# A change to a kernel

A Trainium2 kernel in raw Bass. Each change is traced through the code before it is run; then its result is given, and at the end why.

## The inputs

From the reference program:

~~~python
D_MODEL = 1024
BATCH = 1
SEQ = 1024
DEPTH = 1
PLE_DIM = 256
D_MIX = D_MODEL
GLA_WIDTH = D_MIX // 2
GDN_WIDTH = D_MIX - GLA_WIDTH
GLA_HEADS = 4
GLA_DV = GLA_WIDTH // GLA_HEADS
GLA_DK = GLA_DV // 2
GLA_GATE_RANK = 16
GLA_GATE_NORM = 16.0
GDN_HEADS = 4
GDN_DK = GDN_WIDTH // GDN_HEADS
GDN_DV = GDN_WIDTH // GDN_HEADS
GDN_QKV = 2 * GDN_HEADS * GDN_DK + GDN_HEADS * GDN_DV
CONV_WIDTH = 4
CHUNK = 64
N_EXPERTS = 32
TOP_K = 4
D_FF = D_MODEL
SWIGLU_LIMIT = 7.0
SWIGLU_ALPHA = 1.702
MOE_BLOCK = 128
EPS = 1e-6
IN_SPLITS = (GLA_HEADS * GLA_DK, GLA_HEADS * GLA_DK, GLA_WIDTH, GLA_WIDTH, GLA_GATE_RANK,
             GDN_QKV, GDN_WIDTH, GDN_HEADS, GDN_HEADS)
D_IN = 2 * GLA_HEADS * GLA_DK + 2 * GLA_WIDTH + GLA_GATE_RANK + GDN_QKV + GDN_WIDTH + 2 * GDN_HEADS
kernel_name = 'hybrid_gla_gdn_moe_ple_block'
_drawn_inputs = setup_inputs
def setup_inputs(seed: int = 0) -> dict:
    key = jax.random.key(seed)
    ks = jax.random.split(key, 24)
    f32 = jnp.float32
    def nrm(k, shape, scale):
        return jax.random.normal(k, shape, f32) * scale
    def gain(k, shape):
        return 1.0 + 0.02 * jax.random.normal(k, shape, f32)
    dt = jnp.exp(jax.random.uniform(ks[9], (DEPTH, GDN_HEADS), f32, math.log(1e-3), math.log(1e-1)))
    return {
        'x': nrm(ks[0], (BATCH, SEQ, D_MODEL), 1.0),
        'p': nrm(ks[1], (DEPTH, BATCH, SEQ, PLE_DIM), 1.0),
        'g_mix': gain(ks[2], (DEPTH, D_MODEL)),
        'w_in': nrm(ks[3], (DEPTH, D_MODEL, D_IN), D_MODEL ** -0.5),
        'w_gla_gate': nrm(ks[4], (DEPTH, GLA_GATE_RANK, GLA_HEADS * GLA_DK), GLA_GATE_RANK ** -0.5),
        'b_gla_gate': nrm(ks[5], (DEPTH, GLA_HEADS * GLA_DK), 0.1),
        'g_gla_out': gain(ks[6], (DEPTH, GLA_DV)),
        'w_conv': nrm(ks[7], (DEPTH, CONV_WIDTH, GDN_QKV), CONV_WIDTH ** -0.5),
        'gdn_a_log': jnp.log(jax.random.uniform(ks[8], (DEPTH, GDN_HEADS), f32, 1.0, 16.0)),
        'gdn_dt_bias': dt + jnp.log(-jnp.expm1(-dt)),
        'g_gdn_out': gain(ks[10], (DEPTH, GDN_DV)),
        'w_out': nrm(ks[11], (DEPTH, D_MIX, D_MODEL), D_MIX ** -0.5),
        'g_moe': gain(ks[12], (DEPTH, D_MODEL)),
        'w_router': nrm(ks[13], (DEPTH, D_MODEL, N_EXPERTS), D_MODEL ** -0.5),
        'b_router': nrm(ks[14], (DEPTH, N_EXPERTS), 0.01),
        'w_gate_up': nrm(ks[15], (DEPTH, N_EXPERTS, D_MODEL, 2 * D_FF), D_MODEL ** -0.5),
        'b_gate_up': nrm(ks[16], (DEPTH, N_EXPERTS, 2 * D_FF), 0.01),
        'w_down': nrm(ks[17], (DEPTH, N_EXPERTS, D_FF, D_MODEL), D_FF ** -0.5),
        'b_down': nrm(ks[18], (DEPTH, N_EXPERTS, D_MODEL), 0.01),
        'g_ple_in': gain(ks[19], (DEPTH, D_MODEL)),
        'w_ple_gate': nrm(ks[20], (DEPTH, D_MODEL, D_MODEL), D_MODEL ** -0.5),
        'w_ple_proj': nrm(ks[21], (DEPTH, PLE_DIM, D_MODEL), PLE_DIM ** -0.5),
        'g_ple_post': gain(ks[22], (DEPTH, D_MODEL)),
        'g_final': gain(ks[23], (D_MODEL,)),
    }
def setup_inputs(seed=0):
    import zlib
    import numpy as np
    out = dict(_drawn_inputs(seed))
    spreads = {}
    factors = {'b_gate_up': 8.0,
     'b_down': 8.0,
     'g_ple_in': 21.683,
     'g_ple_post': 21.101,
     'g_final': 8.476}
    for name, (base, spread) in spreads.items():
        noise = np.random.default_rng([zlib.crc32(name.encode()), seed]).standard_normal(out[name].shape)
        drawn = base * np.exp(spread * noise) if base else spread * noise
        out[name] = jnp.asarray(drawn.astype(out[name].dtype))
    for name, factor in factors.items():
        out[name] = (out[name] * factor).astype(out[name].dtype)
    return out
~~~

## The kernel

This version passes the check below. Parts that the changes do not touch are left out, as marked.

~~~python
from contextlib import ExitStack, contextmanager
import numpy as np
import concourse.bass as bass
from concourse import mybir
F32 = mybir.dt.float32
F32R = mybir.dt.float32r
BF16 = mybir.dt.bfloat16
I32 = mybir.dt.int32
U32 = mybir.dt.uint32
ALU = mybir.AluOpType
ACT = mybir.ActivationFunctionType
AX = mybir.AxisListType
P = 128
T, D = 1024, 1024
NT, KT = T // P, D // P
C = 64
NC = T // C
NH = 4
GK = 64
# ... lines 20 to 22 left out
HALF = 512
C_GQK, C_GV, C_GR, C_GLR, C_QKV, C_DZ, C_DAB = 0, 512, 1024, 1536, 1552, 3088, 3600
NQKV = 12
TAPS = 4
CAP = 192
# ... lines 28 to 31 left out
NARROW = sum(ranks for columns, ranks in PASSES if columns > P)
LEVELS = 6
K_ID, K_TRI, K_CHUNK, K_HALF, K_STRICT, K_ONES, K_LEVEL = 0, 128, 256, 384, 640, 768, 896
# ... lines 35 to 43 left out
    same = (i[:, None] // C) == (i[None, :] // C)
# ... lines 45 to 66 left out
    def sem(name):
        sems.append(nc.alloc_semaphore(name=f"{stage}_{name}"))
        return sems[-1]
# ... lines 70 to 78 left out
def project(nc, g, sem):
# ... lines 80 to 82 left out
    BANKS, RING_W = 4, 3
# ... lines 84 to 86 left out
    with ExitStack() as ph:
        def sb(name, shape, dt=F32):
            return ph.enter_context(nc.sbuf_tensor(name, shape, dt))
# ... lines 90 to 97 left out
        ps = ph.enter_context(nc.psum_tensor("project_psum", [P, 8, HALF], F32))
# ... lines 99 to 114 left out
        ident = g.k[:, K_ID:K_ID + P]
# ... lines 116 to 125 left out
        rows = [work[:, i, 0:HALF] for i in range(2)]
# ... lines 127 to 132 left out
        def _(sp):
# ... lines 134 to 144 left out
            with nc.allow_non_contiguous_dma(reason="the columns that the turns need come first"):
                sp.dma_start(ident, g.consts[:, K_ID:K_ID + P]).then_inc(ident_in, 16)
# ... lines 147 to 156 left out
            sp.dma_start(g.heads[:, 0, :], g.gdn_a_log.rearrange("a h -> (a h)").partition_broadcast(P)).then_inc(heads_in, 16)
            sp.dma_start(g.heads[:, 1, :], g.gdn_dt_bias.rearrange("a h -> (a h)").partition_broadcast(P)).then_inc(heads_in, 16)
# ... lines 159 to 165 left out
        def _(pool):
            pool.memset(g.gqkT[:, 0, 0:P + HALF], 0.0).then_inc(blank, 1)
            for n, u in enumerate(BACK):
# ... lines 169 to 176 left out
                with nc.allow_non_contiguous_dma(reason="the 128 columns of one head"):
                    pool.dma_start(dst.rearrange("(t p) d -> p t d", p=P)[:, 4 * h:4 * h + 4, j * P:(j + 1) * P],
                                   rows[n % 2].rearrange("p (t c) -> p t c", t=4)).then_inc(rows_out[n % 2], 16)
# ... lines 180 to 182 left out
        def _(pe):
# ... lines 184 to 193 left out
            def unit(u):
                i, h = UNITS[u]
                bank, cols = 2 + u % BANKS, slice(h * HALF, (h + 1) * HALF)
# ... lines 197 to 268 left out
        def _(act):
# ... lines 270 to 274 left out
            def keep_hi(t):
                for q in range(2):
                    act.wait_ge(turned, 2 * t + q + 1)
                    act.copy(n_hi[:, 4 * q:4 * q + 4, t * P:(t + 1) * P], ps[:, turn_bank(t, q), :].rearrange("p (k c) -> p k c", k=4)).then_inc(n_hi_done, 1)
            def split(i):
# ... lines 280 to 282 left out
                act.copy(w_hi[:, i % RING_W], w[:, i % 2]).then_inc(w_hi_done, 1)
# ... lines 284 to 299 left out
            def l2_square(j):
# ... lines 301 to 304 left out
                act.activation(sq[j % 2], g.qkvT[:, j, :], ACT.Square).then_inc(sq_done, 1)
# ... lines 306 to 319 left out
            def keep_back(n):
# ... lines 321 to 323 left out
                if n < 2 * NH:
                    if n >= 2:
                        act.wait_ge(rows_out[n % 2], 16 * (n // 2))
                    act.copy(rows[n % 2], ps[:, 6 + n % 2, :]).then_inc(gv_kept, 1)
# ... lines 328 to 340 left out
            def head_softplus():
# ... lines 342 to 346 left out
                act.activation(g.heads[:, 0, :], g.heads[:, 0, :], ACT.Exp).then_inc(head_soft, 1)
# ... lines 348 to 354 left out
            for u, (i, h) in enumerate(UNITS):
# ... lines 356 to 362 left out
                elif kind == "small":
                    act.copy(glrT[:, cols], src[0:40, :]).then_inc(emptied, 1)
                elif kind == "qkv":
# ... lines 366 to 370 left out
                    act.copy(raw[j % 2][:, 3 + h * HALF:3 + (h + 1) * HALF], src).then_inc(emptied, 1)
# ... lines 372 to 379 left out
                    if h == 0 and j == 4:
                        act.wait_ge(dab_turned, 1)
                        act.copy(g.dab[:], ps[:, 7, 0:8 * NT].rearrange("p (t c) -> p t c", t=NT)).then_inc(dab_kept, 1)
                else:
# ... lines 384 to 388 left out
                    act.copy(across[:, n % 2], src).then_inc(emptied, 1)
# ... lines 390 to 405 left out
        def _(dve):
            dve.memset(g.eps[:], EPS).then_inc(g.setup_done, 1)
            def keep_lo(t):
                for q in range(2):
                    ks, cols = slice(4 * q, 4 * q + 4), slice(t * P, (t + 1) * P)
                    dve.wait_ge(n_hi_done, 2 * t + q + 1)
                    dve.tensor_tensor(n_lo[:, ks, cols], ps[:, turn_bank(t, q), :].rearrange("p (k c) -> p k c", k=4), n_hi[:, ks, cols].bitcast(F32),
                                      ALU.subtract).then_inc(norm_ready, 1)
            def split(i):
                dve.wait_ge(w_hi_done, i + 1)
                dve.tensor_tensor(w_lo[:, i % RING_W], w[:, i % 2], w_hi[:, i % RING_W].bitcast(F32), ALU.subtract).then_inc(w_lo_done, 1)
# ... lines 417 to 440 left out
            def gate_running_sums():
                for p in range(2):
# ... lines 443 to 446 left out
                    dve.tensor_tensor(g.b[:, p, :], g.b[:, p, :], soft[p], ALU.subtract).then_inc(logs, 1)
# ... lines 448 to 450 left out
                dve.memset(starts.rearrange("p (c i) -> p c i", i=C)[:, :, 0:1], 0.0).then_inc(reset_done, 1)
# ... lines 452 to 454 left out
            def head_y_of():
                dve.wait_ge(heads_in, 32)
                dve.wait_ge(dab_kept, 1)
                dve.tensor_tensor(g.small[:, Y], g.dab[:, :, 0:NH], g.heads[:, 1:2, :].to_broadcast([P, NT, NH]), ALU.add).then_inc(head_y, 1)
# ... lines 459 to 464 left out
            def head_keep():
# ... lines 466 to 468 left out
                dve.tensor_tensor(g.small[:, KDS].rearrange("p t h -> p (t h)"), ps[:, 7, 96:128], g.small[:, BN].rearrange("p t h -> p (t h)"),
                                  ALU.subtract).then_inc(head_kept, 1)
# ... lines 471 to 478 left out
            for j in range(NQKV):
# ... lines 480 to 493 left out
                dve.tensor_tensor(g.qkvT[:, j, :], acc[j % 2], sg, ALU.mult).then_inc(silu_done, 1)
# ... lines 495 to 502 left out
            def gate_product(m):
# ... lines 504 to 506 left out
                dve.tensor_tensor(rows[n % 2], ps[:, 6 + n % 2, :], gsig[n % 2], ALU.mult).then_inc(gate_kept, 1)
# ... lines 508 to 522 left out
    cols = [small if kind == "small" else w_in[0, :, first[kind] + j * P:first[kind] + (j + 1) * P] for kind, j in IN_PIECES]
    return np.ascontiguousarray(np.concatenate(cols, axis=1).reshape(KT, P, -1, P).transpose(2, 1, 0, 3).reshape(-1, P, D))
def gla(nc, g, sem):
    STEPS = [("diag", p) for p in range(2)] + [(l, p) for l in range(LEVELS) for p in range(2)]
    with ExitStack() as ph:
        def sb(name, shape, dt=F32):
            return ph.enter_context(nc.sbuf_tensor(name, shape, dt))
        b = g.b
        A = sb("gla_scores", [P, NH, NT, C])
        cut = sb("gla_level_masks", [P, 1 + LEVELS, C])
# ... lines 533 to 537 left out
        S = sb("gla_states", [P, 2, NC, P])
# ... lines 539 to 541 left out
        on = sb("gla_out_normed", [P, 2, HALF])
        ps = ph.enter_context(nc.psum_tensor("gla_psum", [P, 8, HALF], F32))
# ... lines 544 to 546 left out
        masks_done, q_dist, k_dist = sem("level_masks"), sem("q_distance"), sem("k_distance")
# ... lines 548 to 551 left out
        ident = g.k[:, K_ID:K_ID + P]
# ... lines 553 to 570 left out
        def _(pool):
            pool.memset(A[:], 0.0).then_inc(zeroed, 1)
            pool.memset(K[:], 0.0).then_inc(zeroed, 1)
            def k_distance(n):
# ... lines 575 to 578 left out
                pool.tensor_tensor(halves(dist[:, n % 2, :], level)[0], middle(level, p), halves(b[:, p, :], level)[0], ALU.subtract).then_inc(k_dist, 1)
# ... lines 580 to 595 left out
        def _(pe):
            for n, (level, p) in enumerate(STEPS):
# ... lines 598 to 602 left out
                for parity in range(2):
                    rows = slice(GK * parity, GK * (parity + 1))
# ... lines 605 to 614 left out
            for q in range(4):
                p, half = q // 2, q % 2
                pe.wait_ge(kd_done, p + 1)
                pe.wait_ge(kept, 2 * len(STEPS) - 2 * (1 - p))
# ... lines 619 to 623 left out
            def update(c):
                t, r = c // 2, c % 2
                rows = slice(C * r, C * (r + 1))
# ... lines 627 to 636 left out
            def output(t):
# ... lines 638 to 644 left out
                bank = 4 + t % 2
                for h in range(NH):
                    for r in range(2):
                        rows = slice(C * r, C * (r + 1))
                        pe.matmul(ps[rows, bank, h * P:(h + 1) * P], A[rows, h, t, :], g.gv[rows, t, h * P:(h + 1) * P],
                                  start=(h == 0), stop=False, skip_group_check=True)
                    for r in range(2):
                        mm = pe.matmul(ps[C * r:C * (r + 1), bank, h * P:(h + 1) * P], qe[:, h, t * P + C * r:t * P + C * (r + 1)],
                                       S[:, h // 2, 2 * t + r, :], start=False, stop=(h == NH - 1), skip_group_check=True)
                mm.then_inc(out_done, 1)
            def turn_out(t):
# ... lines 656 to 658 left out
                for h in range(NH):
                    mm = pe.transpose(ps[:, 6 + t % 2, h * P:(h + 1) * P], on[:, t % 2, h * P:(h + 1) * P], ident)
# ... lines 661 to 672 left out
        def _(act):
            act.activation(dec[:], b[:].rearrange("p a (c i) -> p a c i", i=C)[:, :, :, C - 1], ACT.Exp, scale=1.0 / 16).then_inc(chunk_exp, 1)
            for n in range(2, len(STEPS)):
# ... lines 676 to 681 left out
            act.wait_ge(q_done, len(STEPS) - 2)
            act.wait_ge(k_done, len(STEPS) - 2)
            for p in range(2):
                act.activation(dist[:, p, :], b[:, p, :], ACT.Exp, scale=1.0 / 16).then_inc(chunk_exp, 1)
            for q in range(4):
                p, half = q // 2, q % 2
                act.wait_ge(k_turned, q + 1)
                act.copy(kdn[:, 4 * half:4 * half + 4, p * P:(p + 1) * P], ps[:, q, :].rearrange("p (t c) -> p t c", t=4)).then_inc(k_natural, 1)
# ... lines 690 to 704 left out
        def _(dve):
            def q_distance(n):
                level, p = STEPS[n]
# ... lines 708 to 710 left out
                dve.tensor_tensor(halves(dist[:, n % 2, :], level)[1], halves(b[:, p, :], level)[1], middle(level, p), ALU.subtract).then_inc(q_dist, 1)
            def q_level(n):
                level, p = STEPS[n]
# ... lines 714 to 718 left out
            def keep(n):
                level, p = STEPS[n]
                mask = cut[:, 0 if level == "diag" else 1 + level, :]
                for parity in range(2):
                    dve.wait_ge(score_done, 2 * n + parity + 1)
                    dve.copy_predicated(A[:, 2 * p + parity], mask.bitcast(I32).unsqueeze(1).to_broadcast([P, NT, C]),
# ... lines 725 to 727 left out
            for r in range(2):
                rows, cols = slice(C * r, C * (r + 1)), slice(C * r, C * (r + 1))
                dve.tensor_copy(cut[rows, 0, :], g.k[rows, K_ID:K_ID + P][:, cols]).then_inc(masks_done, 1)
                dve.tensor_copy(cut[rows, 1:, :], g.k[rows, K_LEVEL:K_LEVEL + LEVELS * P].rearrange("p (l c) -> p l c", c=P)[:, :, cols]).then_inc(masks_done, 1)
            dve.memset(Q[:], 0.0).then_inc(zeroed, 1)
            dve.wait_ge(masks_done, 4)
            dve.wait_ge(zeroed, 3)
            def last_distance(p):
                v = b[:, p, :].rearrange("p (a i) -> p a i", i=C)
                dve.wait_ge(score_done, 2 * len(STEPS) - 2 * (1 - p))
                dve.tensor_tensor(Q[:, p, :].rearrange("p (a i) -> p a i", i=C), v[:, :, C - 1:C].to_broadcast([P, NC, C]), v,
                                  ALU.subtract).then_inc(last_dist, 1)
            for n in range(len(STEPS)):
                keep(n)
                if n + 2 < len(STEPS):
                    q_level(n + 2)
                if n + 4 < len(STEPS):
                    q_distance(n + 4)
                if n + 2 >= len(STEPS):
                    last_distance(n + 2 - len(STEPS))
# ... lines 748 to 750 left out
            for p in range(2):
                dve.wait_ge(chunk_exp, 4 + p)
                dve.wait_ge(rest_zeroed, 2)
                for e in range(2):
                    rows = slice(GK * e, GK * (e + 1))
                    dve.tensor_tensor(qe[rows, 2 * p + e, :], g.gqkT[rows, p, :], dist[rows, p, :], ALU.mult).then_inc(qe_done, 1)
# ... lines 757 to 763 left out
            def norm(t):
# ... lines 765 to 770 left out
                for h in range(NH):
                    cols = slice(h * P, (h + 1) * P)
# ... lines 773 to 775 left out
                state(c)
            for t in range(NT):
                norm(t)
                for c in (2 * t + 4, 2 * t + 5):
                    if c < NC - 1:
                        state(c)
def delta(nc, g, sem):
# ... lines 783 to 793 stand in the diff
        small, decS = g.small, g.decS
# ... lines 795 to 810 stand in the diff
        sol_done, w_kept, u_kept = sem("sol_done"), sem("w_kept"), sem("u_kept")
        s_zero, ws_done, delta_done, upd_done, s_decayed, s_done = (sem(n) for n in (
            "state_zero", "ws_done", "delta", "update", "state_decayed", "state"))
        out_done, squares, roots, inverses, normed, o_turned, o_kept = (sem(n) for n in (
            "out", "out_squares", "out_roots", "out_inverse", "out_normed", "out_turned", "out_kept"))
        ROWS, BROW, KK, QK, KN, VN, TURN = 0, 1, 2, 3, 4, 5, 6
        STEPS = [(l, t) for l in range(1, LEVELS) for t in range(NT)]
        NORM_GATE, NORM_ON = [4, 5], [2, 3]
# ... lines 819 to 825 stand in the diff
                sp.dma_start(tmp[:, NORM_GATE[t % 2], :], g.gates_dram[1].rearrange("(t p) d -> t p d", p=P)[t]).then_inc(gate_in[t % 2], 16)
# ... lines 827 to 851 stand in the diff
                    pool.wait_ge(s_zero, 1)
                else:
                    pool.wait_ge(s_done, c)
                pool.tensor_tensor(heads(S[:, (c + 1) % 2, :]), heads(S[:, c % 2, :]), over(decS[:, r, t, :]), ALU.mult).then_inc(s_decayed, 1)
        @block.tensor
        def _(pe):
            def mm4(bank, lhs, rhs, **kw):
# ... lines 859 to 864 stand in the diff
                cols = slice(t * P, (t + 1) * P)
                pe.wait_ge(scaled, 2 * t + 1)
                if t >= 1:
                    pe.wait_ge(row_exp, t)
                    pe.wait_ge(apart, NH * t)
# ... lines 870 to 876 stand in the diff
                if t >= 1:
                    pe.wait_ge(nat_done, 2 * NH * t)
                    pe.wait_ge(v_done, NH * t)
                for bank, at in ((KN, NH), (VN, 2 * NH)):
                    for h in range(NH):
                        mm = pe.transpose(ps[:, bank, h * P:(h + 1) * P], g.qkvT[:, at + h, cols], ident)
                    mm.then_inc(kv_turned, 1)
            for t in range(NT):
# ... lines 885 to 893 stand in the diff
            for s in range(N + 2):
                if s < N:
                    l, t = STEPS[s]
                    pe.wait_ge(cut, s + 1)
                    if s < NT:
                        pe.wait_ge(first_kept, t + 1)
                    else:
# ... lines 901 to 923 stand in the diff
                    pe.wait_ge(z_used, N)
# ... lines 925 to 934 stand in the diff
                    pe.wait_ge(o_kept, t)
                for h in range(NH):
                    mm = pe.transpose(ps[:, 6, h * P:(h + 1) * P], part(tmp[:, NORM_ON[t % 2], :], h), ident)
                mm.then_inc(o_turned, 1)
            for c in range(NC):
                t, r = c // 2, c % 2
                rows = slice(C * r, C * (r + 1))
# ... lines 942 to 948 stand in the diff
                    pe.wait_ge(s_done, c)
                if c >= 2:
                    pe.wait_ge(delta_done, c - 1)
                state = S[:, c % 2, :]
                for h in range(NH):
                    mm = pe.matmul(ps[rows, c % 2, h * P:(h + 1) * P], wT[:, t, h * P + C * r:h * P + C * (r + 1)], part(state, h),
                                   start=True, stop=True)
# ... lines 956 to 958 left out
                for h in range(NH):
                    mm = pe.matmul(ps[rows, 4 + t % 2, h * P:(h + 1) * P], g.qkvT[:, h, cols], part(state, h),
                                   start=(h == 0), stop=False, skip_group_check=True)
                pe.wait_ge(delta_done, c + 1)
                if c < NC - 1:
                    if c >= 2:
                        pe.wait_ge(s_done, c - 1)
                    for h in range(NH):
                        mm = pe.matmul(ps[:, 2 + c % 2, h * P:(h + 1) * P], g.qkvT[rows, NH + h, t * P:(t + 1) * P],
                                       tmp[rows, t % 2, h * P:(h + 1) * P], start=True, stop=True)
# ... lines 969 to 971 left out
                if r == 1:
                    pe.wait_ge(masked, NT)
                    for h in range(NH):
                        mm = pe.matmul(ps[:, 4 + t % 2, h * P:(h + 1) * P], part(aqk[:, t, :], h), part(tmp[:, t % 2, :], h),
# ... lines 976 to 980 left out
        def _(act):
            for t in range(NT):
# ... lines 983 to 985 left out
                act.activation(tmp[:, 2 + t % 2, :], ps[:, ROWS, :], ACT.Exp).then_inc(row_exp, 1)
                act.wait_ge(apart, NH * (t + 1))
                act.activation(E_[:, t, :], E_[:, t, :], ACT.Exp).then_inc(pair_exp, 1)
                act.wait_ge(kv_turned, 2 * t + 1)
                for h in range(NH):
                    act.activation(bk[:, t, h * P:(h + 1) * P], ps[:, KN, h * P:(h + 1) * P], ACT.Copy,
                                   scale=small[:, BKE, t, h:h + 1]).then_inc(nat_done, 1)
                    act.activation(g.qkvT[:, NH + h, t * P:(t + 1) * P], ps[:, KN, h * P:(h + 1) * P], ACT.Copy,
                                   scale=small[:, KDS, t, h:h + 1]).then_inc(nat_done, 1)
                act.wait_ge(kv_turned, 2 * t + 2)
                for h in range(NH):
                    act.activation(g.qkvT[:, 2 * NH + h, t * P:(t + 1) * P], ps[:, VN, h * P:(h + 1) * P], ACT.Copy,
# ... lines 998 to 1018 stand in the diff
            for t in range(NT):
                act.wait_ge(out_done, t + 1)
                for h in range(NH):
                    act.activation(bk[:, 0, h * P:(h + 1) * P], ps[:, 4 + t % 2, h * P:(h + 1) * P], ACT.Square,
                                   accum_out=stat[:, 0, t, h:h + 1]).then_inc(squares, 1)
                act.wait_ge(squares, NH * (t + 1))
                act.activation(stat[:, 1, t, :], stat[:, 0, t, :], ACT.Sqrt, scale=1.0 / P, bias=g.eps[:, 0:1]).then_inc(roots, 1)
# ... lines 1026 to 1029 left out
        def _(dve):
            def scale(t):
                for slot, what, by in ((0, tri, GN), (1, ident, BETA)):
                    if t >= 1:
                        dve.wait_ge(rows_done, 2 * t - 1 + slot)
                    dve.tensor_tensor(heads(tmp[:, slot, :]), what.unsqueeze(1).to_broadcast([P, NH, P]), over(small[:, by, t, :]),
                                      ALU.mult).then_inc(scaled, 1)
            scale(0)
            for t in range(NT):
                cols = slice(t * P, (t + 1) * P)
                dve.wait_ge(row_exp, t + 1)
                for h in range(NH):
                    dve.tensor_scalar(E_[:, t, h * P:(h + 1) * P], ps[:, ROWS, h * P:(h + 1) * P], small[:, BN, t, h:h + 1], 0.0,
                                      ALU.subtract, ALU.min).then_inc(apart, 1)
                if t + 1 < NT:
                    scale(t + 1)
                dve.wait_ge(kq_done, 2 * t + 2)
                dve.wait_ge(row_exp, t + 1)
                dve.tensor_tensor(g.qkvT[:, 0:NH, cols], g.qkvT[:, 0:NH, cols], heads(tmp[:, 2 + t % 2, :]), ALU.mult).then_inc(qd_done, 1)
                dve.wait_ge(pair_exp, t + 1)
# ... lines 1050 to 1064 stand in the diff
            def norm_out(t):
                dve.wait_ge(roots, t + 1)
                dve.reciprocal(stat[:, 1, t, :], stat[:, 1, t, :]).then_inc(inverses, 1)
                dve.wait_ge(inverses, t + 1)
                dve.wait_ge(gate_in[t % 2], 16 * (t // 2 + 1))
                if t >= 2:
                    dve.wait_ge(o_turned, t - 1)
                for h in range(NH):
                    cols = slice(h * P, (h + 1) * P)
                    dve.scalar_tensor_tensor(out=tmp[:, NORM_ON[t % 2], cols], in0=ps[:, 4 + t % 2, cols], scalar=stat[:, 1, t, h:h + 1],
                                             in1=tmp[:, NORM_GATE[t % 2], cols], op0=ALU.mult, op1=ALU.mult).then_inc(normed, 1)
            dve.wait_ge(u_kept, NT)
            dve.wait_ge(s_zero, 1)
            for c in range(NC):
                t, r = c // 2, c % 2
                rows = slice(C * r, C * (r + 1))
# ... lines 1081 to 1083 left out
                dve.tensor_tensor(tmp[rows, t % 2, :], u[rows, t, :], ps[rows, c % 2, :], ALU.subtract).then_inc(delta_done, 1)
# ... lines 1085 to 1091 left out
def route(nc, g, sem):
    with ExitStack() as ph:
        def sb(name, shape, dt=F32):
            return ph.enter_context(nc.sbuf_tensor("rt_" + name, shape, dt))
# ... lines 1096 to 1102 left out
        rows = xnT[:, 0:6]
# ... lines 1104 to 1111 left out
        ps = ph.enter_context(nc.psum_tensor("rt_psum", [P, 8, HALF], F32))
        ident = g.k[:, K_ID:K_ID + P]
# ... lines 1114 to 1126 left out
        def _(sp):
            for i, s in enumerate(w_out_in):
# ... lines 1129 to 1134 left out
            sp.dma_start(rows[:, 0:4], g.b_gate_up.rearrange("a e (j c) -> (a e j) c", c=P).rearrange("(q r) c -> r q c", r=P)).then_inc(rows_in, 16)
            sp.dma_start(rows[:, 4:6], g.b_down.rearrange("a e (j c) -> (a e j) c", c=P).rearrange("(q r) c -> r q c", r=P)).then_inc(rows_in, 16)
# ... lines 1137 to 1150 left out
        def _(pe):
            def turn_biases():
                pe.wait_ge(rows_in, 32)
                for q in range(6):
                    mm = pe.transpose(ps[:, 6 + q // 4, (q % 4) * P:(q % 4 + 1) * P], rows[:, q], ident)
# ... lines 1156 to 1167 left out
            def turn_tile(t):
# ... lines 1169 to 1171 left out
                for q in range(2):
                    for i in range(4):
                        mm = pe.transpose(ps[:, 4 + q, i * P:(i + 1) * P], xn[:, t % 2, (4 * q + i) * P:(4 * q + i + 1) * P], ident)
# ... lines 1175 to 1210 left out
        def _(act):
            def keep_turned(t):
                for q in range(2):
# ... lines 1214 to 1216 left out
                    act.copy(xnT[:, 4 * q:4 * q + 4, :], ps[:, 4 + q, :].rearrange("p (k c) -> p k c", k=4)).then_inc(kept, 1)
# ... lines 1218 to 1292 left out
class Experts:
    GATE_UP = [(0, 1), (2, 3)]
    DOWN = (4, 5)
    TURN, LIST = 6, 7
    def __init__(self, nc, g, sem, ph):
        self.nc, self.g = nc, g
        def sb(name, shape, dt=F32):
            return ph.enter_context(nc.sbuf_tensor("ex_" + name, shape, dt))
# ... lines 1301 to 1325 left out
        self.ps = ph.enter_context(nc.psum_tensor("ex_psum", [P, 8, HALF], F32))
# ... lines 1327 to 1348 left out
        self.ident = g.k[:, K_ID:K_ID + P]
    def dve_find(self, dve, x, e):
        dve.wait_ge(self.list_summed, x)
        dve.tensor_tensor(self.mark[:], self.g.k[:, K_IOTA:K_IOTA + CAP].unsqueeze(1).to_broadcast([P, NT, CAP]),
                          self.g.place[:, :, bass.ds(e, 1)].to_broadcast([P, NT, CAP]), ALU.is_equal).then_inc(self.marked, 1)
    def gather(self, pool, x, fill, narrow=False):
# ... lines 1355 to 1360 left out
        for rows, index, n in ((self.rows_a[:], self.list_a, 0), (self.rows_b[0:CAP - P, :], self.list_b, 1)):
            pool.indirect_dma_start(out=rows, out_offset=None, in_=self.g.xn_dram,
                                    in_offset=bass.IndirectOffsetOnAxis(ap=index[:, 0:1], axis=0)).then_inc(self.rows_in[n], 16)
    def pe_list(self, pe, x, narrow=False):
        pe.wait_ge(self.marked, x + 1)
        pe.wait_ge(self.listed, 2 * x)
        for width, lo, at in ((P, 0, 0),) if narrow else ((P, 0, 0), (CAP - P, P, 2)):
# ... lines 1368 to 1371 left out
    def dve_list(self, dve, x, narrow=False, skipped=0):
# ... lines 1373 to 1380 left out
        for width, to, at in ((P, self.list_a, 0), (CAP - P, self.list_b, 2)):
# ... lines 1382 to 1431 left out
    def dve_slots(self, dve):
# ... lines 1433 to 1448 left out
        dve.tensor_tensor(g.share[:], g.top[:, :, 0:TOPK], g.neg[:, :, 1:2].to_broadcast([P, NT, TOPK]), ALU.mult).then_inc(self.share_done, 1)
# ... lines 1450 to 1454 left out
    def pe_turn_x(self, pe, x, fill, q, narrow=False, skipped=0):
# ... lines 1456 to 1467 left out
    def act_keep_x(self, act, x, fill, q, after, width=CAP):
        act.wait_ge(self.turned, fill + q + 1)
        act.wait_ge(self.gu_done, after)
        act.copy(self.xT[:, 2 * q:2 * q + 2, 0:width], self.turned_x(q).rearrange("p (i c) -> p i c", i=2)[:, :, 0:width]).then_inc(self.turn_kept, 1)
# ... lines 1472 to 1476 left out
        for half, bank in ((0, gate_bank), (1, up_bank)):
# ... lines 1478 to 1508 left out
    def pe_down(self, pe, m, c, width):
        w = ring_slot(self.g, 8 + c).rearrange("p (k n) -> p k n", k=KT)
        bank = self.DOWN[c % 2]
# ... lines 1512 to 1526 left out
    def pe_turn_y(self, pe, fill, kept, q, narrow=False):
# ... lines 1528 to 1539 left out
        mm.then_inc(self.turned, 3 if narrow and q == 1 else 1)
    def dve_keep_y(self, dve, y, fill, q, narrow=False):
# ... lines 1542 to 1546 left out
        dve.tensor_copy(to[0:n, (q % 2) * HALF:(q % 2 + 1) * HALF], self.ps[0:n, self.TURN, :]).then_inc(self.turn_kept, 3 if narrow and q == 1 else 1)
    def store(self, sp, fill, dst_a, dst_b, narrow=False):
# ... lines 1549 to 1555 left out
def experts(nc, g, sem):
    with ExitStack() as ph:
        x = Experts(nc, g, sem, ph)
        block = ph.enter_context(nc.Block())
        def rows(region):
            part = g.y_dram.rearrange("(r n) d -> r n d", n=CAP)[bass.ds(region, 1)].rearrange("a n d -> (a n) d")
# ... lines 1562 to 1585 left out
        def _(sp):
# ... lines 1587 to 1592 left out
            sp.dma_start(unused, x.y_b[:].unsqueeze(1).to_broadcast([CAP - P, E - NARROW, D])).then_inc(x.y_out[1], 16)
# ... lines 1594 to 1628 left out
            def fill(r):
                into = g.y_dram[Y_FIRST:, :].rearrange("(r n p) d -> r p n d", r=ROUNDS - 1, p=P)[bass.ds(r - 1, 1)]
                sp.dma_start(into.rearrange("a p n d -> (a p) n d"),
                             x.y_a[:].unsqueeze(1).to_broadcast([P, Y_ROUND // P, D])).then_inc(x.filled, 16)
# ... lines 1633 to 1653 left out
        def _(pe):
# ... lines 1655 to 1671 left out
            def passes(first, end, columns):
                cuts = sorted({first, end} | {c for c in (NARROW - 1, NARROW + 1) if first < c < end})
# ... lines 1674 to 1698 left out
        def _(act):
            act.copy(x.sig[:, 0, 0, 0:1], g.eps[:, 0:1]).then_inc(x.yT_kept, 4)
# ... lines 1701 to 1758 left out
def split_product(pe, out, left_hi, left_lo, right_hi, right_lo, tiles, before=None):
# ... lines 1760 to 1766 left out
def finish(nc, g, sem):
    with ExitStack() as ph:
        def sb(name, shape, dt=F32):
            return ph.enter_context(nc.sbuf_tensor("fi_" + name, shape, dt))
        w_gate, w_proj, post, final = g.ple_weights
        w_hi, w_lo = sb("w_gate_hi", [P, KT, D], F32R), sb("w_gate_lo", [P, KT, D], F32R)
        y = [sb("rows", [P, TOPK, D]), g.ring_a[:, 0:2].rearrange("p s (k n) -> p (s k) n", n=D)]
# ... lines 1774 to 1782 left out
        ps = ph.enter_context(nc.psum_tensor("fi_psum", [P, 8, HALF], F32))
        ident = g.k[:, K_ID:K_ID + P]
# ... lines 1785 to 1790 left out
        sq, root, inv = (sem(n) for n in ("squares", "roots", "inverses"))
# ... lines 1792 to 1875 left out
        def _(act):
# ... lines 1877 to 1881 left out
            def keep_hi(t):
                if t >= 2:
                    act.wait_ge(gated, t - 1)
                for q in range(2):
                    act.wait_ge(turned, 2 * t + q + 1)
                    act.copy(h_hi[:, t % 2, 4 * q:4 * q + 4, :], ps[:, 6 + q, :].rearrange("p (k c) -> p k c", k=4)).then_inc(h_hi_done, 1)
# ... lines 1888 to 1892 left out
            def sigmoid(t):
                act.wait_ge(gated, t + 1)
                act.wait_ge(inv, t + 1)
# ... lines 1896 to 1903 left out
            for k in range(KT):
                if k == 4:
                    for n in range(4):
                        act.wait_ge(p_turned, n + 1)
                        act.copy(pT[:, n // 2, (n % 2) * HALF:(n % 2 + 1) * HALF], ps[:, n, :]).then_inc(p_kept, 1)
# ... lines 1909 to 1919 left out
            act.wait_ge(inv, NT)
# ... lines 1921 to 1936 left out
        def _(dve):
# ... lines 1938 to 1955 left out
            def keep_lo(t):
                if t >= 2:
                    dve.wait_ge(gated, t - 1)
                for q in range(2):
                    ks = slice(4 * q, 4 * q + 4)
                    dve.wait_ge(h_hi_done, 2 * t + q + 1)
                    dve.tensor_tensor(h_lo[:, t % 2, ks, :], ps[:, 6 + q, :].rearrange("p (k c) -> p k c", k=4),
                                      h_hi[:, t % 2, ks, :].bitcast(F32), ALU.subtract).then_inc(h_lo_done, 1)
            def inverse(t):
                dve.wait_ge(root, t + 1)
                dve.reciprocal(stat[:, 3, t:t + 1], stat[:, 3, t:t + 1]).then_inc(inv, 1)
# ... lines 1967 to 2033 left out
def program(nc, arrays, out):
# ... lines 2035 to 2049 left out
    g.y_dram = nc.dram_tensor("y_dram", (Y_FIRST + (ROUNDS - 1) * Y_ROUND, D), F32).ap()
    with ExitStack() as ctx:
        def sb(name, shape, dt=F32):
            return ctx.enter_context(nc.sbuf_tensor(name, shape, dt))
# ... lines 2054 to 2059 left out
        with ExitStack() as mixed:
            with ExitStack() as mixers:
# ... lines 2062 to 2064 left out
                g.heads = mixers.enter_context(nc.sbuf_tensor("head_parameters", [P, 2, NH], F32))
                g.qkvT = mixers.enter_context(nc.sbuf_tensor("qkvT", [P, NQKV, T], F32))
# ... lines 2067 to 2118 left out
~~~

## The check

Each version is built for the chip and then run in the instruction-level simulator with its race detector on. The run must end, and the outputs must be finite and agree with the reference within bounds. A version can fail by a data race, a semaphore race, a deadlock, NaN or inf, wrong values, a read of memory that it has not written, or a refusal by the build. The simulator fills memory that was never written with NaN and refuses most reads of bytes that still belong to an earlier tile. The race detector takes semaphore waits and drains, with what follows from them, as order. Queue order serves between TensorE's matmuls and transposes, except in the row-tile case below; on another engine it does not order a compute instruction's write after an earlier compute instruction's read, whatever the distance. It also counts as data races, when nothing orders them, two engines on one PSUM bank and 32-partition quadrant, reads included; two matmuls from different row tiles of one tiling mode into one bank and quadrant; and two Pool instructions in which different Q7 cores both read or both write the same 16 partitions, the cores being counted from each operand's start partition. A wait on an engine's compute instruction covers its earlier compute instructions. Most reads of SBUF or PSUM bytes last written under another tensor's name are refused, padding included.

## Change 1, to the kernel above

~~~diff
--- before.py
+++ after.py
@@ -783,11 +783,13 @@
     with ExitStack() as ph:
         def sb(name, shape, dt=F32):
             return ph.enter_context(nc.sbuf_tensor("dn_" + name, shape, dt))
-        G = NH * P
+        G, H = NH * P, NH * C
         E_ = sb("pair_decay", [P, NT, G])
-        LT = sb("lower_T", [P, NT, G])
-        inv_T = sb("inv_T", [P, NT, G])
-        inv = sb("inv", [P, NT, G])
+        LT = sb("lower_T", [P, NT, H])
+        inv_T = sb("inv_T", [P, NT, H])
+        inv = sb("inv", [P, NT, H])
+        u = sb("u", [P, NT, G])
+        cuts = sb("level_masks", [P, 1 + LEVELS, C])
         aqk = sb("scores_T", [P, NT, G])
         bk = sb("beta_k", [P, NT, G])
         tmp = sb("tmp", [P, 6, G])
@@ -795,16 +797,24 @@
         S = sb("state", [P, 2, G])
         stat = sb("stat", [P, 2, NT, NH])
         ps = ph.enter_context(nc.psum_tensor("dn_psum", [P, 8, HALF], F32))
-        wT, u = E_, LT
+        wT = E_
+        half_rows = [slice(C * r, C * (r + 1)) for r in range(2)]
         ident, tri = g.k[:, K_ID:K_ID + P], g.k[:, K_TRI:K_TRI + P]
         def heads(ap):
             return ap.rearrange("p (h c) -> p h c", h=NH)
+        def narrow(ap):
+            return ap.rearrange("p (h c) -> p h c", h=NH)
+        def mask(l):
+            return cuts[:, l, :].unsqueeze(1).to_broadcast([P, NH, C])
+        def w_bank(t):
+            return 0 if t % 2 else 4
         def over(ap):
             return ap.unsqueeze(2).to_broadcast([P, NH, P])
         gate_in = [sem(f"gate_in{i}") for i in range(2)]
         scaled, rows_done, kq_done, kv_turned = sem("scaled_triangles"), sem("rows"), sem("kk_qk"), sem("kv_turned")
         row_exp, apart, pair_exp, prod, masked, qd_done, nat_done, v_done = (sem(n) for n in (
             "row_exp", "apart", "pair_exp", "products", "scores_masked", "q_decayed", "k_natural", "v_natural"))
+        masks_done = sem("level_masks_ready")
         cut0, inv0, first_turned, first_kept = sem("first_cut"), sem("inv_T_first"), sem("first_turned"), sem("first_kept")
         cut, x_done, x_kept, z_done, z_used, t_done, t_kept = (sem(n) for n in (
             "cut", "x_done", "x_kept", "z_done", "z_used", "inv_turned", "inv_kept"))
@@ -819,7 +829,7 @@
         block = ph.enter_context(nc.Block())
         @block.sync
         def _(sp):
-            sp.wait_ge(w_kept, NT)
+            sp.wait_ge(w_kept, 2 * NT)
             for t in range(NT):
                 if t >= 2:
                     sp.wait_ge(normed, NH * (t - 1))
@@ -827,25 +837,30 @@
         @block.gpsimd
         def _(pool):
             pool.memset(S[:, 0, :], 0.0).then_inc(s_zero, 1)
+            pool.wait_ge(s_zero, 1)
+            for r, rows in enumerate(half_rows):
+                if r == 1:
+                    pool.wait_ge(masks_done, 2)
+                pool.tensor_copy(cuts[rows, LEVELS, :], ident[rows, rows]).then_inc(masks_done, 1)
+                pool.wait_ge(masks_done, 2 * r + 1)
+                pool.tensor_copy(cuts[rows, 0:LEVELS, :], g.k[rows, K_LEVEL:K_LEVEL + LEVELS * P].rearrange("p (l c) -> p l c", c=P)[:, :, rows]).then_inc(masks_done, 1)
+            pool.wait_ge(masks_done, 4)
             for t in range(NT):
-                pool.wait_ge(prod, 3 * t + 1)
+                pool.wait_ge(prod, 4 * t + 1)
                 pool.tensor_tensor(heads(aqk[:, t, :]), heads(aqk[:, t, :]), tri.unsqueeze(1).to_broadcast([P, NH, P]), ALU.mult).then_inc(masked, 1)
-                pool.wait_ge(prod, 3 * t + 3)
+                pool.wait_ge(prod, 4 * t + 4)
                 if t >= 1:
                     pool.wait_ge(inv0, t)
-                pool.tensor_tensor(heads(tmp[:, 5, :]), heads(LT[:, t, :]), g.k[:, K_LEVEL:K_LEVEL + P].unsqueeze(1).to_broadcast([P, NH, P]),
-                                   ALU.mult).then_inc(cut0, 1)
+                pool.tensor_tensor(narrow(tmp[:, 5, 0:H]), narrow(LT[:, t, :]), mask(0), ALU.mult).then_inc(cut0, 1)
                 pool.wait_ge(cut0, t + 1)
-                pool.tensor_tensor(heads(inv_T[:, t, :]), ident.unsqueeze(1).to_broadcast([P, NH, P]), heads(tmp[:, 5, :]),
-                                   ALU.subtract).then_inc(inv0, 1)
+                pool.tensor_tensor(narrow(inv_T[:, t, :]), mask(LEVELS), narrow(tmp[:, 5, 0:H]), ALU.subtract).then_inc(inv0, 1)
             for s, (l, t) in enumerate(STEPS):
                 if s == 0:
                     pool.wait_ge(cut0, NT)
                     pool.wait_ge(inv0, NT)
                 if s >= 2:
                     pool.wait_ge(x_done, s - 1)
-                mask = g.k[:, K_LEVEL + l * P:K_LEVEL + (l + 1) * P]
-                pool.tensor_tensor(heads(tmp[:, s % 2, :]), heads(LT[:, t, :]), mask.unsqueeze(1).to_broadcast([P, NH, P]), ALU.mult).then_inc(cut, 1)
+                pool.tensor_tensor(narrow(tmp[:, s % 2, 0:H]), narrow(LT[:, t, :]), mask(l), ALU.mult).then_inc(cut, 1)
             for c in range(NC - 1):
                 t, r = c // 2, c % 2
                 if c == 0:
@@ -859,6 +874,18 @@
                 for h in range(NH):
                     mm = pe.matmul(ps[:, bank, h * P:(h + 1) * P], lhs(h), rhs(h), start=True, stop=True)
                 return mm
+            def by_chunk(bank, lhs, rhs):
+                for h in range(NH):
+                    cols = slice(h * C, (h + 1) * C)
+                    for rows in half_rows:
+                        mm = pe.matmul(ps[rows, bank, cols], lhs[rows, cols], rhs[rows, cols], start=True, stop=True)
+                return mm
+            def turn_by_chunk(bank, what):
+                for h in range(NH):
+                    cols = slice(h * C, (h + 1) * C)
+                    for rows in half_rows:
+                        mm = pe.matmul(ps[rows, bank, cols], what[rows, cols], ident[rows, rows], start=True, stop=True)
+                return mm
             ones = g.k[:, K_ONES:K_ONES + P]
             keep_running(pe, ps[:, TURN, :], g.k, 2)
             for t in range(NT):
@@ -870,7 +897,7 @@
                 pe.matmul(ps[:, ROWS, :], ones, tmp[:, 0, :], start=True, stop=True).then_inc(rows_done, 1)
                 pe.wait_ge(scaled, 2 * t + 2)
                 if t >= 1:
-                    pe.wait_ge(prod, 3 * t)
+                    pe.wait_ge(prod, 4 * t)
                 pe.matmul(ps[:, BROW, :], ones, tmp[:, 1, :], start=True, stop=True).then_inc(rows_done, 1)
                 mm4(KK, lambda h: g.qkvT[:, NH + h, cols], lambda h: g.qkvT[:, NH + h, cols]).then_inc(kq_done, 1)
                 mm4(QK, lambda h: g.qkvT[:, NH + h, cols], lambda h: g.qkvT[:, h, cols]).then_inc(kq_done, 1)
@@ -885,9 +912,7 @@
                 pe.wait_ge(inv0, t + 1)
                 if t >= 2:
                     pe.wait_ge(first_kept, t - 1)
-                for h in range(NH):
-                    mm = pe.transpose(ps[:, TURN + t % 2, h * P:(h + 1) * P], inv_T[:, t, h * P:(h + 1) * P], ident)
-                mm.then_inc(first_turned, 1)
+                turn_by_chunk(TURN + t % 2, inv_T[:, t, :]).then_inc(first_turned, 1)
             def part(ap, h):
                 return ap[:, h * P:(h + 1) * P]
             N = len(STEPS)
@@ -901,23 +926,21 @@
                         pe.wait_ge(t_kept, s - NT + 1)
                     if s >= 2:
                         pe.wait_ge(x_kept, s - 1)
-                    mm4(s % 2, lambda h: part(tmp[:, s % 2, :], h), lambda h: part(inv[:, t, :], h)).then_inc(x_done, 1)
+                    by_chunk(s % 2, tmp[:, s % 2, 0:H], inv[:, t, :]).then_inc(x_done, 1)
                 if 1 <= s <= N:
                     q = s - 1
                     l, t = STEPS[q]
                     pe.wait_ge(x_kept, q + 1)
                     if q >= 2:
                         pe.wait_ge(z_used, q - 1)
-                    mm4(2 + q % 2, lambda h: part(tmp[:, 2 + q % 2, :], h), lambda h: part(inv_T[:, t, :], h)).then_inc(z_done, 1)
+                    by_chunk(2 + q % 2, tmp[:, 2 + q % 2, 0:H], inv_T[:, t, :]).then_inc(z_done, 1)
                 if s >= 2 and STEPS[s - 2][0] < LEVELS - 1:
                     q = s - 2
                     l, t = STEPS[q]
                     pe.wait_ge(z_used, q + 1)
                     if q >= 2:
                         pe.wait_ge(t_kept, q - 1)
-                    for h in range(NH):
-                        mm = pe.transpose(ps[:, 4 + q % 2, h * P:(h + 1) * P], part(inv_T[:, t, :], h), ident)
-                    mm.then_inc(t_done, 1)
+                    turn_by_chunk(4 + q % 2, inv_T[:, t, :]).then_inc(t_done, 1)
             for t in range(NT):
                 cols = slice(t * P, (t + 1) * P)
                 if t == 0:
@@ -925,10 +948,18 @@
                     pe.wait_ge(t_kept, N - NT)
                     pe.wait_ge(nat_done, 2 * NH * NT)
                 if t >= 2:
-                    pe.wait_ge(w_kept, t - 1)
+                    pe.wait_ge(w_kept, 2 * t - 2)
                     pe.wait_ge(u_kept, t - 1)
-                mm4(4 + t % 2, lambda h: part(bk[:, t, :], h), lambda h: part(inv_T[:, t, :], h)).then_inc(sol_done, 1)
-                mm4(6 + t % 2, lambda h: part(inv_T[:, t, :], h), lambda h: g.qkvT[:, 2 * NH + h, cols]).then_inc(sol_done, 1)
+                for h in range(NH):
+                    for r, rows in enumerate(half_rows):
+                        mm = pe.matmul(ps[:, w_bank(t) + r, h * C:(h + 1) * C], bk[rows, t, h * P:(h + 1) * P],
+                                       inv_T[rows, t, h * C:(h + 1) * C], start=True, stop=True)
+                mm.then_inc(sol_done, 1)
+                for h in range(NH):
+                    for rows in half_rows:
+                        mm = pe.matmul(ps[rows, 6 + t % 2, h * P:(h + 1) * P], inv_T[rows, t, h * C:(h + 1) * C], g.qkvT[rows, 2 * NH + h, cols],
+                                       start=True, stop=True)
+                mm.then_inc(sol_done, 1)
             def turn_out(t):
                 pe.wait_ge(normed, NH * (t + 1))
                 if t >= 1:
@@ -942,7 +973,7 @@
                 cols = slice(t * P + C * r, t * P + C * (r + 1))
                 if c == 0:
                     pe.wait_ge(s_zero, 1)
-                    pe.wait_ge(w_kept, NT)
+                    pe.wait_ge(w_kept, 2 * NT)
                     pe.wait_ge(u_kept, NT)
                     pe.wait_ge(qd_done, NT)
                 else:
@@ -998,21 +1029,22 @@
                                    scale=small[:, BETA, t, h:h + 1]).then_inc(v_done, 1)
             for t in range(NT):
                 act.wait_ge(first_turned, t + 1)
-                act.copy(inv[:, t, :], ps[:, TURN + t % 2, :]).then_inc(first_kept, 1)
+                act.copy(inv[:, t, :], ps[:, TURN + t % 2, 0:H]).then_inc(first_kept, 1)
             N = len(STEPS)
             for s in range(N + 2):
                 if s < N:
                     act.wait_ge(x_done, s + 1)
                     if s >= 2:
                         act.wait_ge(z_done, s - 1)
-                    act.copy(tmp[:, 2 + s % 2, :], ps[:, s % 2, :]).then_inc(x_kept, 1)
+                    act.copy(tmp[:, 2 + s % 2, 0:H], ps[:, s % 2, 0:H]).then_inc(x_kept, 1)
                 if s >= 2 and STEPS[s - 2][0] < LEVELS - 1:
                     q = s - 2
                     act.wait_ge(t_done, q + 1)
-                    act.copy(inv[:, STEPS[q][1], :], ps[:, 4 + q % 2, :]).then_inc(t_kept, 1)
+                    act.copy(inv[:, STEPS[q][1], :], ps[:, 4 + q % 2, 0:H]).then_inc(t_kept, 1)
             for t in range(NT):
                 act.wait_ge(sol_done, 2 * t + 1)
-                act.copy(wT[:, t, :], ps[:, 4 + t % 2, :]).then_inc(w_kept, 1)
+                for r in range(2):
+                    act.copy(wT[:, t, :].rearrange("p (h r c) -> p h r c", h=NH, r=2)[:, :, r, :], narrow(ps[:, w_bank(t) + r, 0:H])).then_inc(w_kept, 1)
             def keep_out(t):
                 act.wait_ge(o_turned, t + 1)
                 act.activation(g.mixB[:, :, t * P:(t + 1) * P], heads(ps[:, 6, :]), ACT.Copy, scale=g.par[:, R_GDN:R_GDN + 1]).then_inc(o_kept, 1)
@@ -1050,15 +1082,16 @@
                 dve.wait_ge(rows_done, 2 * t + 2)
                 dve.tensor_tensor(aqk[:, t, :], ps[:, QK, :], E_[:, t, :], ALU.mult).then_inc(prod, 1)
                 if t >= 1:
-                    dve.wait_ge(prod, 3 * t)
+                    dve.wait_ge(prod, 4 * t)
                 dve.tensor_tensor(tmp[:, 4, :], ps[:, BROW, :], E_[:, t, :], ALU.mult).then_inc(prod, 1)
-                dve.wait_ge(prod, 3 * t + 2)
-                dve.tensor_tensor(LT[:, t, :], ps[:, KK, :], tmp[:, 4, :], ALU.mult).then_inc(prod, 1)
+                dve.wait_ge(prod, 4 * t + 2)
+                for rows in half_rows:
+                    dve.tensor_tensor(narrow(LT[rows, t, :]), heads(ps[rows, KK, :])[:, :, rows], heads(tmp[rows, 4, :])[:, :, rows], ALU.mult).then_inc(prod, 1)
             for s, (l, t) in enumerate(STEPS):
                 dve.wait_ge(z_done, s + 1)
                 if s >= NT and l < LEVELS:
                     dve.wait_ge(t_done, s - NT + 1)
-                dve.tensor_tensor(inv_T[:, t, :], inv_T[:, t, :], ps[:, 2 + s % 2, :], ALU.subtract).then_inc(z_used, 1)
+                dve.tensor_tensor(inv_T[:, t, :], inv_T[:, t, :], ps[:, 2 + s % 2, 0:H], ALU.subtract).then_inc(z_used, 1)
             for t in range(NT):
                 dve.wait_ge(sol_done, 2 * t + 2)
                 dve.tensor_copy(u[:, t, :], ps[:, 6 + t % 2, :]).then_inc(u_kept, 1)
~~~

### Trace

**1. The diff, hunk by hunk.**
- Allocation: `LT`, `inv_T`, `inv` shrink from G=512 to H=256 columns. `u` becomes its own tensor and `cuts` [P, 7, 64] is new.
- Helpers: `half_rows`, `narrow`, `mask`, `w_bank` (even t: 4, odd t: 0), and semaphore `masks_done`.
- Sync: waits `w_kept` 2*NT before writing tmp slots 4 and 5.
- Pool: four copies fill `cuts`; the `prod` thresholds go to 4 per tile; cuts and first inverses are narrow.
- PE: `by_chunk` and `turn_by_chunk` use 64-row operands in banks 0–5 and TURN 6/7. The w product goes to `w_bank(t) + r`, the u product to 6/7.
- ACT: narrow copies, and two `w_kept` increments per tile.
- DVE: `LT` in two half-row instructions, narrow `inv_T` update.

**2. Space and names.** The three old tensors held 3 × 16384 = 49152 bytes per partition. Now 3 × 8192 + 16384 + 1792 = 42752. Space shrinks. `u` is fully written by `dve.tensor_copy(u[:, t, :], ...)` for all eight t before `u_kept` reaches NT, which DVE waits for. `cuts` slots 0–5 and slot 6 are written for both partition halves. No read meets foreign bytes there.

**3. Pool copies and Q7 cores.** With r=1 an operand starts at partition 64, so core 0 serves 64–79, while a full instruction gives these to core 4. Does anything overlap unordered? The memset of `S` is followed by `wait_ge(s_zero, 1)`. Copy 1 increments `masks_done` to 1; copy 2 waits 1; copy 3 waits 2; copy 4 waits 3; the loop waits 4. The Trainium skill states that consecutive Pool instructions are no barrier between the cores and that a completion wait is needed; each shift of cores here has one. Later uses of `cuts` start at partition 0 and come after `wait_ge(masks_done, 4)`.

**4. Mask contents.** `g.k[rows, K_LEVEL...][:, :, rows]` takes level l's diagonal block for chunk r. `ident[rows, rows]` for r=1 is partitions 64–127 by columns 64–127, a 64×64 identity. `mask(l)` has shape [128, 4, 64] and matches `narrow(LT[:, t, :])`, whose 256 columns split as 4 × 64. `mask(LEVELS)` is the identity, as `inv_T` needs.

**5. `prod` counts.** Per tile DVE increments for aqk (4t+1), tmp slot 4 (4t+2), LT half 0 (4t+3), LT half 1 (4t+4).
- t=0: Pool waits 1 for aqk and 4 for LT.
- t=3: DVE waits 12 before overwriting tmp slot 4, so both LT halves of t=2 have read it. It then waits 14 for its own tmp write. PE waits 12 before BROW and so before KK and QK.
- t=7: Pool waits 29 and 32, and 32 is the total.

All increments are on DVE, and no DVE wait in this loop depends on Pool, so no cycle opens.

**6. LT halves.** `heads(ps[rows, KK, :])[:, :, rows]` is [64, 4, 64], the diagonal block of each head. The output and `heads(tmp[rows, 4, :])[:, :, rows]` have the same shape and start partition. Only one tensor comes from PSUM, and there is only one SBUF input. Legal.

**7. `by_chunk` values.** The old product was tmp^T @ inv on 128×128 blocks whose nonzeros lay within chunks. Now block r gives tmp_r^T @ inv_r at `ps[rows, bank, cols]`. `turn_by_chunk` gives what_r^T @ I, the transposed block in place. Every matmul has start and stop true, so another head's clearing of written bits does not alter finished data.

**8. Row tiles in one bank.** r=0 uses row tile 0 and writes partitions 0–63; r=1 uses row tile 64 and writes 64–127. These are the same bank but disjoint quadrants, so within `by_chunk`, `turn_by_chunk` and the u product the two row tiles never meet. The w product differs: both r write all 128 partitions. Would they collide? `ps[:, w_bank(t) + r, ...]` gives them separate banks: t=0 uses 4 and 5, t=1 uses 0 and 1.

**9. Entry into the w product.** At t=0 bank 4 last held transposes with row tile 64 in its upper quadrants, and row tile 0 now writes there. The wait `t_kept, N - NT` = 32 equals all turns (levels 1–4, 8 each), and ACT waited for every `t_done`. For t=1, banks 0 and 1 held x: at s=N=40, PE waited `x_kept, 40`. Both old writes and ACT's reads are closed. Banks 6 and 7 held the first turns, kept before the x steps through `first_kept`.

**10. Reuse of the w banks.** ACT increments `w_kept` twice per tile. At t=2 PE waits 2, both copies of t=0. At t=3 it waits 4, which covers t=1; at t=7 it waits 12, which covers t=5. While ACT reads banks 4 and 5 of t=0, PE may write u in bank 6 and w of t=1 in banks 0 and 1: no shared bank. `u_kept, t - 1` closes banks 6 and 7 against DVE.

**11. w and u layout.** w: `bk[rows, t, h*P...]` is 64×128 and the moving `inv_T` 64×64, so the output is 128×64 for chunk r. ACT writes it to `(h r c)` at r, column h*128 + 64r + c. The later read `wT[:, t, h * P + C * r:...]` is exactly that. u: inv_T_r^T @ v_r fills `ps[rows, 6 + t % 2, h*P...]`, 512 columns on both halves, so the full-width copy reads written data. Two increments per t keep `sol_done` thresholds 2t+1 and 2t+2 right.

**12. Step loop, first, middle, last.**
- s=0: Pool writes tmp[0] after `cut0` 8 and `inv0` 8. These imply `prod` 32, and before it DVE waited `rows_done` 16, so PE finished reading the scaled triangles. x goes to bank 0; DVE's earlier PSUM reads precede that `prod`, ACT's precede `first_kept`.
- s=10 (l=2, t=2): x waits `t_kept` 3, the turned inverse of step 2. DVE waits `t_done` 3 before changing inv_T, so the turn has read it. ACT waits `z_done` 9 before reusing tmp[2].
- s=39: DVE waits `t_done` 32, which is reached. There is no turn for l=5.

All PSUM reads are 0:H, the columns that the four heads write.

**13. The recurrence.** PE waits `w_kept` 16 and `u_kept` 8 before bank 0, so ACT's last read of banks 0 and 1 (t=7) is over. The update matmuls put row tile r into bank 2+r over all quadrants; the z products there used both row tiles, but `z_used, N` was waited for. Output banks 4 and 5 follow the same `w_kept` 16. The sync engine writes tmp[4] and tmp[5] after 16 as well, and the chain `w_kept` → `sol_done` → `inv0`, `z_used` covers Pool's slot 5 and DVE's slot 4.

**14. Left-out lines.** A few lines of the recurrence, ACT's output part and DVE's tail are not printed; nothing printed shows a stale `w_kept` or `prod` threshold.

**15. Weighing.** No fault was met. The riskiest new access is the w product, whose row tiles both cover every quadrant. It is closed by `w_bank(t) + r` together with `pe.wait_ge(w_kept, 2 * t - 2)` and, at entry, the waits on `t_kept` and `x_kept`. Second is the Pool copy at partition 64, closed by the `masks_done` waits. The forecast is a pass.

Verdict before the run: it passes the check (chance of passing: 91 in 100).

### Result

The version passed the check. It also gave the right result on a Trainium2 chip.

## Why change 1 passed

A near version failed with a data race:

~~~text
RaceCondition: Serialization hazard (Pool instruction with Q7 core 4 writing SBUF partitions 64-79 then Pool instruction with Q7 core 0 writing SBUF partitions 64-79): the earlier instruction is Pool instruction #59 and engine Pool is only synchronized with Pool instructions through #58 when the current instruction issues; two Q7 cores both reading, or both writing, the same 16 SBUF partitions at the same time can corrupt data and hang the Pool engine (seen on trn2 hardware). Make the Pool engine wait for the earlier instruction's completion before it issues the current one.
Earlier instruction:
[cut]
~~~

From that version to this one:

~~~diff
--- before.py
+++ after.py
@@ -807,4 +807,6 @@
         def mask(l):
             return cuts[:, l, :].unsqueeze(1).to_broadcast([P, NH, C])
+        def w_bank(t):
+            return 0 if t % 2 else 4
         def over(ap):
             return ap.unsqueeze(2).to_broadcast([P, NH, P])
@@ -836,6 +838,10 @@
         def _(pool):
             pool.memset(S[:, 0, :], 0.0).then_inc(s_zero, 1)
-            for rows in half_rows:
+            pool.wait_ge(s_zero, 1)
+            for r, rows in enumerate(half_rows):
+                if r == 1:
+                    pool.wait_ge(masks_done, 2)
                 pool.tensor_copy(cuts[rows, LEVELS, :], ident[rows, rows]).then_inc(masks_done, 1)
+                pool.wait_ge(masks_done, 2 * r + 1)
                 pool.tensor_copy(cuts[rows, 0:LEVELS, :], g.k[rows, K_LEVEL:K_LEVEL + LEVELS * P].rearrange("p (l c) -> p l c", c=P)[:, :, rows]).then_inc(masks_done, 1)
             pool.wait_ge(masks_done, 4)
@@ -947,5 +953,5 @@
                 for h in range(NH):
                     for r, rows in enumerate(half_rows):
-                        mm = pe.matmul(ps[:, 4 + r, (t % 2) * H + h * C:(t % 2) * H + (h + 1) * C], bk[rows, t, h * P:(h + 1) * P],
+                        mm = pe.matmul(ps[:, w_bank(t) + r, h * C:(h + 1) * C], bk[rows, t, h * P:(h + 1) * P],
                                        inv_T[rows, t, h * C:(h + 1) * C], start=True, stop=True)
                 mm.then_inc(sol_done, 1)
@@ -1039,5 +1045,5 @@
                 act.wait_ge(sol_done, 2 * t + 1)
                 for r in range(2):
-                    act.copy(wT[:, t, :].rearrange("p (h r c) -> p h r c", h=NH, r=2)[:, :, r, :], narrow(ps[:, 4 + r, (t % 2) * H:(t % 2 + 1) * H])).then_inc(w_kept, 1)
+                    act.copy(wT[:, t, :].rearrange("p (h r c) -> p h r c", h=NH, r=2)[:, :, r, :], narrow(ps[:, w_bank(t) + r, 0:H])).then_inc(w_kept, 1)
             def keep_out(t):
                 act.wait_ge(o_turned, t + 1)
~~~

The easiest place to break was the new mask fill on Pool. `pool.memset(S[:, 0, :], 0.0)` starts at partition 0, so Q7 core 4 writes partitions 64-79. The first copy with r=1, `cuts[rows, LEVELS, :]`, starts at partition 64, so core 0 writes those same partitions. The check text and the message give the rule: such a pair needs a completion wait, and Pool queue order is not one.

The near version had no wait between the memset and that copy. Its message names core 4 and then core 0, both writing 64-79. The r=0 copies cover only partitions 0-63, so the earlier instruction, #59, is likely the memset. The `w_bank` lines in the same diff concern a separate hazard that this message does not report: the near version wrote w of t=1 into the banks of t=0, which ACT may still be reading.

Here `pool.wait_ge(s_zero, 1)` waits for the memset directly. `pool.wait_ge(masks_done, 2)` before the r=1 copies also covers it, because a wait on an engine's compute instruction covers its earlier compute instructions. With either alone the pair should stay ordered (not run). `pool.wait_ge(masks_done, 4)`, already in the near version, orders the copies before the full-width instructions, where core 4 has partitions 64-79 again.

The trace in hindsight. The forecast was right. Step 3 decided it: it counted the cores from partition 64, paired the memset with the shifted copies and followed each wait. Step 15 ranked this place second and credited the `masks_done` waits; that holds, since the threshold 2 covers the memset as well, beside the direct `s_zero` wait. Step 14 left the unprinted lines of the recurrence, ACT's output part and DVE's tail open; the pass settles them for the check, and the chip run gave the right result.

To carry over. When Pool copies start at partition 64 next to Pool instructions that start at 0, recount the Q7 cores from each operand's start partition. Then look for a completion wait between every two instructions in which different cores write, or read, the same 16 partitions, an unrelated memset included.
